# Block with convolution, spatial gating, causal attention and gated feed-forward

A Trainium2 kernel in Tile, and a series of changes to it. Each change is traced through the code, then its result is given.

The kernel splits fp32 operands into high and low F32R parts and forms each projection and feed-forward product with three matmuls in `mm3`. It projects the input in two halves of 1024 tokens, feeding a convolution branch, a gating branch and the q, k and v tensors kept in DRAM. A software-pipelined loop over `units` then computes causal attention, while generators in `ready` slip output projections between its steps. The feed-forward part works with seven block products per group: h blocks and down-projection weights sit in the pools `tha` and `thb`, and the combined activations pass through `s_d`. Tile dependencies, slot releases and the first-write order within each tag order the engines and DMAs.

## The inputs

The reference program's inputs, by name, type and shape:

~~~text
x: float32 [1, 2048, 1024]
g_mix: float32 [1, 1024]
w_in: float32 [1, 1024, 2560]
conv_w: float32 [1, 31, 256]
conv_b: float32 [1, 256]
conv_ln_g: float32 [1, 256]
conv_ln_b: float32 [1, 256]
sgu_ln_g: float32 [1, 256]
sgu_ln_b: float32 [1, 256]
sgu_w: float32 [1, 4, 128, 128]
sgu_b: float32 [1, 4, 128]
g_out: float32 [1, 1024]
w_out: float32 [1, 1024, 1024]
g_ffn: float32 [1, 1024]
w_up: float32 [1, 1024, 5632]
ffn_conv_w: float32 [1, 3, 5632]
ffn_conv_b: float32 [1, 5632]
w_down: float32 [1, 2816, 1024]
g_final: float32 [1024]
~~~

## The kernel

This version passes the check below. Parts that the changes do not touch are left out, as marked.

~~~python
from contextlib import ExitStack
import concourse.bass as bass
import concourse.tile as tile
from concourse import mybir
from concourse.masks import make_identity
from concourse._compat import with_exitstack
F32 = mybir.dt.float32
F32R = mybir.dt.float32r
AF = mybir.ActivationFunctionType
ALU = mybir.AluOpType
PSUM = bass.MemoryType.PSUM
DRAM = bass.MemoryType.DRAM
P = 128
EPS = 1e-6
@with_exitstack
def kernel_body(
    ctx: ExitStack,
    tc: tile.TileContext,
    x: bass.AP,
    g_mix: bass.AP,
    w_in: bass.AP,
    conv_w: bass.AP,
# ... lines 23 to 38 left out
):
    nc = tc.nc
    V, G, A, T = nc.vector, nc.gpsimd, nc.scalar, nc.tensor
    S, D = x.shape[1], x.shape[2]
    KD = D // P
    HALF = S // 2
    NTH = HALF // P
    CONV_K = conv_w.shape[1]
    HALO = CONV_K - 1
    D_FF = w_down.shape[1]
    NF = D_FF // P
    NPAIR = 4
    NKB = S // P
    NQ = S // 512
    KH = KD // 2
# ... lines 54 to 59 left out
    cpool = ctx.enter_context(tc.tile_pool(name="cpool", bufs=1))
    dpool = ctx.enter_context(tc.tile_pool(name="dpool", bufs=1, space=DRAM))
    qh_d = dpool.tile([NPAIR, P, S], F32R, tag="qh_d", name="qh_d")
    ql_d = dpool.tile([NPAIR, P, S], F32R, tag="ql_d", name="ql_d")
    kh_d = dpool.tile([NPAIR, P, S], F32R, tag="kh_d", name="kh_d")
    kl_d = dpool.tile([NPAIR, P, S], F32R, tag="kl_d", name="kl_d")
    v_d = dpool.tile([NKB, P, NPAIR * 256], F32R, tag="v_d", name="v_d")
    vr_d = dpool.tile([S + 1, NPAIR * P], F32, tag="vr_d", name="vr_d")
    yh_d = dpool.tile([8, P, S], F32R, tag="yh_d", name="yh_d")
    yl_d = dpool.tile([8, P, S], F32R, tag="yl_d", name="yl_d")
    x1_d = dpool.tile([NKB, P, D], F32, tag="x1_d", name="x1_d")
    NFH = NF // 2
    s_d = dpool.tile([2, 7, NFH, P, 512], F32, tag="s_d", name="s_d")
    wd_d = dpool.tile([4, P, NFH, 512], F32, tag="wd_d", name="wd_d")
    hc_d = dpool.tile([2, 7, 4, P, 512], F32, tag="hc_d", name="hc_d")
    def dma32(dst, src):
        nc.sync.dma_start(dst.bitcast(F32), src.bitcast(F32))
    ident = cpool.tile([P, P], F32, tag="ident", name="ident")
    mhalf = cpool.tile([P, 16], F32, tag="mhalf", name="mhalf")
    ones = cpool.tile([P, 1], F32, tag="ones", name="ones")
    vec1 = cpool.tile([P, 92], F32, tag="vec1", name="vec1")
    vec2 = cpool.tile([P, 176], F32, tag="vec2", name="vec2")
    vend = cpool.tile([P, NPAIR, NKB], F32, tag="vend", name="vend")
# ... lines 83 to 87 left out
    sgub_c = vec1[:, 88:92]
    def rstd(dst, ms, tmp):
        V.tensor_scalar(tmp, ms, EPS, None, op0=ALU.add)
        G.tensor_tensor(dst, tmp, mhalf[:, : ms.shape[-1]], op=ALU.pow)
    def mm3(ps, lh, ll, rh, rl, start, stop):
        T.matmul(ps, lh, rh, start=start, stop=False)
        T.matmul(ps, lh, rl, start=False, stop=False)
        T.matmul(ps, ll, rh, start=False, stop=stop)
    def split_pool(hi, lo, src):
        A.copy(hi, src)
        G.tensor_tensor(lo, src, hi, op=ALU.subtract)
    cl, cr = ExitStack(), ExitStack()
    def pool(stack, name, bufs, side="left", space=None):
        kw = {"space": space} if space is not None else {}
        return stack.enter_context(
            tc.tile_pool(name=name, bufs=bufs, side=side, reuse_waits="tile", **kw)
        )
# ... lines 105 to 116 left out
    wst_h = gp.tile([P, 4, P], F32R, tag="wst_h", name="wst_h")
    wst_l = gp.tile([P, 4, P], F32R, tag="wst_l", name="wst_l")
    glu = gp.tile([P, 2, HALO + HALF], F32, tag="glu", name="glu")
    lnc = [gp.tile([P, 256], F32, tag=f"ln{n}", name=f"ln{n}") for n in range(4)]
    clng, clnb, slng, slnb = lnc
    def constants():
# ... lines 123 to 125 left out
        z1 = bp.tile([1, NPAIR * P], F32, tag="b4", name="z1")
        V.memset(z1, 0.0)
        nc.sync.dma_start(vr_d[0:1], z1)
        r1 = bp.tile([92, P], F32, tag="b4", name="r1")
# ... lines 130 to 134 left out
        pt = bt.tile([P, 512], F32, tag="bt", name="pt1")
        T.transpose(pt[:, :92], r1, ident[:92, :92])
        V.tensor_copy(vec1, pt[:, :92])
    def ffn_constants():
        for h in range(2):
            r_ = bp.tile([88, P], F32, tag="b4", name="r_")
# ... lines 141 to 151 left out
            pt = bt.tile([P, 512], F32, tag="bt", name="pt2")
            T.transpose(pt[:, :88], r_, ident[:88, :88])
            V.tensor_copy(vec2[:, 88 * h : 88 * h + 88], pt[:, :88])
    def branch_constants():
        for t_, src in zip(lnc, (conv_ln_g, conv_ln_b, sgu_ln_g, sgu_ln_b)):
            nc.sync.dma_start(t_, src[0].partition_broadcast(P))
        wsr = bp.tile([P, 4, P], F32, tag="b4", name="wsr")
        nc.sync.dma_start(wsr, sgu_w[0].rearrange("h t s -> t h s"))
        wsm = bp.tile([P, 4, P], F32, tag="b4", name="wsm")
# ... lines 161 to 165 left out
        pt = bt.tile([P, 512], F32, tag="bt", name="ptw")
# ... lines 167 to 173 left out
    def load_x(hf, ch):
        hs = []
        for j in range(4):
            xi = xp.tile([P, D], F32, tag="xi", name="xi")
            nc.sync.dma_start(xi, xt[hf * NTH + ch * 4 + j])
            hs.append(xi)
        return hs
    def norm_x(hs):
        for xi in hs:
            junk = bp.tile([P, D], F32, tag="b4", name="junk")
            ms = sp.tile([P, 1], F32, tag="ms", name="ms")
            A.activation(junk, xi, AF.Square, scale=1.0 / 32.0, accum_out=ms)
            tm = sp.tile([P, 1], F32, tag="tm", name="tm")
            r = sp.tile([P, 1], F32, tag="r", name="r")
            rstd(r, ms, tm)
            V.tensor_scalar(xi, xi, r, None, op0=ALU.mult)
    def transpose_x(hs):
        hi = hp.tile([P, KD, 512], F32R, tag="hTh", name="hTh")
        lo = hp.tile([P, KD, 512], F32R, tag="hTl", name="hTl")
        for k in range(KD):
            pt = tp.tile([P, 512], F32, tag="tp", name="ptn")
# ... lines 195 to 204 left out
    def load_w(c0):
        his, los = [], []
        for j in range(KH):
            raw = rp.tile([P, 2, 512], F32, tag="raw", name="raw")
            nc.sync.dma_start(raw, w_in_r[:, 2 * j : 2 * j + 2, c0 : c0 + 512])
            wh = wp.tile([P, 2, 512], F32R, tag="wh", name="wh")
            wl = wp.tile([P, 2, 512], F32R, tag="wl", name="wl")
            split_pool(wh, wl, raw)
            his.append(wh)
            los.append(wl)
        return his, los
    def proj_t(w, ct, h):
        ps = pj.tile([P, 512], F32, tag="pj", name="pjt")
        cs = slice(ct * P, (ct + 1) * P)
        for k in range(KD):
            mm3(
                ps, w[0][k // 2][:, k % 2, cs], w[1][k // 2][:, k % 2, cs],
                h[0][:, k, :], h[1][:, k, :], k == 0, k == KD - 1,
            )
        return ps
    def proj_d(w, h, jj):
        ps = pj.tile([P, 512], F32, tag="pj", name="pjd")
        ts_ = slice(jj * P, (jj + 1) * P)
        for k in range(KD):
            mm3(
                ps, h[0][:, k, ts_], h[1][:, k, ts_],
                w[0][k // 2][:, k % 2, :], w[1][k // 2][:, k % 2, :],
                k == 0, k == KD - 1,
            )
        return ps
    def layernorm(dst, src, gb, bb, eng):
        mv = sp.tile([P, 4, 2], F32, tag="mv", name="mv")
        for j in range(4):
            st = sp.tile([P, 6], F32, tag="st", name="st")
            V.bn_stats(st, src[:, j, :])
            V.bn_aggr(mv[:, j, :], st)
        tm = sp.tile([P, 4], F32, tag="tm4", name="tm4")
        rs = sp.tile([P, 4], F32, tag="rs4", name="rs4")
# ... lines 243 to 254 left out
    def branch_rms(y):
        ms = sp.tile([P, 4], F32, tag="ms4", name="ms4")
        for j in range(4):
            jk = bp.tile([P, 256], F32, tag="jk", name="jk", bufs=1)
            A.activation(
                jk, y[:, j, :], AF.Square, scale=1.0 / 16.0, accum_out=ms[:, j : j + 1]
            )
        tm = sp.tile([P, 4], F32, tag="tm4", name="tm4b")
        rs = sp.tile([P, 4], F32, tag="rs4", name="rs4b")
        rstd(rs, ms, tm)
        for j in range(4):
            V.tensor_scalar(y[:, j, :], y[:, j, :], rs[:, j : j + 1], None, op0=ALU.mult)
    def store_t(src, row0, tok0):
        for t in range(2):
            pt = bt.tile([P, 512], F32, tag="bt", name="pst")
# ... lines 270 to 274 left out
            yh = ep.tile([P, 512], F32R, tag="eh", name="yh")
            yl = ep.tile([P, 512], F32R, tag="el", name="yl")
# ... lines 277 to 282 left out
    def conv_steps(cvs):
        for t in range(2):
            cv = gp.tile([P, HALF], F32, tag="cv", name="cv", bufs=2)
            cvs.append(cv)
            pc = cvp.tile([P, HALF], F32, tag="pc", name="pc")
# ... lines 288 to 299 left out
    def advance(gen, n):
        for _ in range(n):
            next(gen, None)
    def branch_a_tail(cvs, hf, q4):
        xc = bp.tile([P, 4, 256], F32, tag="b4", name="xc")
        for j2 in range(2):
            pt = bt.tile([P, 2, 256], F32, tag="bt", name="pta")
# ... lines 307 to 314 left out
        ya = bp.tile([P, 4, 256], F32, tag="b4", name="ya")
# ... lines 316 to 321 left out
    def branch_b_norm(uv):
        vn = uv[:, :, 256:512]
        layernorm(vn, vn, slng, slnb, G)
        vh = bp.tile([P, 4, 4, 64], F32R, tag="b4", name="vh")
        vl = bp.tile([P, 4, 4, 64], F32R, tag="b4", name="vl")
        vnv = vn.rearrange("p n (h d) -> p h n d", h=4)
        split_pool(vh, vl, vnv)
        return vh, vl
    def branch_b_tail(uv, vh, vl, hf, q4):
        yb = bp.tile([P, 4, 256], F32, tag="b4", name="yb")
        for h0 in (0, 2):
            pm = pj.tile([P, 2, 4, 64], F32, tag="pj", name="pm")
# ... lines 334 to 353 left out
    norm_x(xs)
    hT.append(transpose_x(xs))
    later = []
    def after(n, fn):
        later.append([n, fn])
    def tick():
        for e in list(later):
            e[0] -= 1
            if e[0] <= 0:
                later.remove(e)
                e[1]()
    def v_steps(vs, vp, n):
        G.tensor_tensor(vp, vp, vs, op=ALU.subtract)
        vt = ep.tile([P, NPAIR, 4, 64], F32R, tag="vt", name="vt", bufs=2)
        dv = vp.rearrange("p (a b d) -> p a b d", a=NPAIR, b=2)
        A.copy(vt[:, :, 0:4:3, :], dv)
        for b in range(2):
            G.tensor_tensor(
                vt[:, :, 1 + b, :], dv[:, :, b, :], vt[:, :, 3 * b, :],
                op=ALU.subtract,
            )
        dma32(v_d[n], vt.rearrange("p a b d -> p (a b d)"))
    for hf in range(2):
        for ch in range(2):
            for t in range(2):
                pg = proj_t(w, 2 + t, hT[ch])
                sg = ep.tile([P, 512], F32, tag="sg", name="sg", bufs=1)
                A.activation(sg, pg, AF.Sigmoid)
                pv = proj_t(w, t, hT[ch])
                V.tensor_tensor(
                    glu[:, t, HALO + ch * 512 : HALO + (ch + 1) * 512], pv, sg,
                    op=ALU.mult,
                )
                tick()
# ... lines 388 to 394 left out
        for q4 in range(2):
            uv = bp.tile([P, 4, 512], F32, tag="uv", name="uv", bufs=2)
            for j in range(4):
                ps = proj_d(w, hT[q4], j)
                A.activation(uv[:, j, :], ps, AF.Gelu)
                advance(conv, 2)
                tick()
            uvs.append((uv, *branch_b_norm(uv)))
        for c0, hd, ld in ((1536, kh_d, kl_d), (1024, qh_d, ql_d)):
            w = load_w(c0)
            for ct in range(NPAIR):
                for ch in range(2):
                    ps = proj_t(w, ct, hT[ch])
                    eh = ep.tile([P, 512], F32R, tag="eh", name="eh")
                    el = ep.tile([P, 512], F32R, tag="el", name="el")
                    A.copy(eh, ps)
                    V.tensor_tensor(el, ps, eh, op=ALU.subtract)
                    t0 = hf * HALF + ch * 512
                    dma32(hd[ct, :, t0 : t0 + 512], eh)
                    dma32(ld[ct, :, t0 : t0 + 512], el)
                    advance(conv, 2 if c0 == 1536 else 3)
                    tick()
                    if c0 == 1536 and ct in (0, 2) and ch == 1:
                        after(4, branch_b_tail(*uvs[ct // 2], hf, ct // 2))
        w = load_w(2048)
        nxt = []
        for j in range(NTH):
            if hf == 0 and j == 2:
                xs = load_x(1, 0)
                norm_x(xs)
            if hf == 0 and j == 4:
                nxt.append(transpose_x(xs))
                xs = load_x(1, 1)
                norm_x(xs)
            ps = proj_d(w, hT[j // 4], j % 4)
            n = hf * NTH + j
            vs = ep.tile([P, 512], F32, tag="eh", name="vs")
            vp = ep.tile([P, 512], F32, tag="el", name="vp")
# ... lines 433 to 444 left out
        if hf == 0:
            w = load_w(0)
            nxt.append(transpose_x(xs))
            hT = nxt
    def load_q(tiles, qs, pr):
        qA, qB = tiles
        t_s = slice(qs * 512, (qs + 1) * 512)
        dma32(qA[0:64], qh_d[pr, 0:64, t_s])
        dma32(qA[64:128], ql_d[pr, 0:64, t_s])
        dma32(qB[0:64], ql_d[pr, 64:128, t_s])
        dma32(qB[64:128], qh_d[pr, 64:128, t_s])
        return tiles
    def load_kv(tiles, kc, pr):
        kA, kB, lA, lB, vv = tiles
        k_s = slice(kc * 512, (kc + 1) * 512)
        for hd, th_, tl_ in ((0, kA, lA), (1, kB, lB)):
            hr = slice(64 * hd, 64 * hd + 64)
            for r in (slice(0, 64), slice(64, 128)):
                dma32(th_[r], kh_d[pr, hr, k_s])
                dma32(tl_[r], kl_d[pr, hr, k_s])
        dma32(
            vv,
            v_d[kc * 4 : kc * 4 + 4, :, pr * 256 : (pr + 1) * 256].rearrange(
                "n p c -> p n c"
            ),
        )
        return tiles
    pre = [
        xp.tile([P, D], F32R, tag="xi", name=f"pre{i}").rearrange("p (a c) -> p a c", a=2)
        for i in range(4)
    ]
    first_q = load_q((pre[0][:, 0, :], pre[0][:, 1, :]), 0, 0)
    first_kv = load_kv(
        (
            pre[1][:, 0, :], pre[1][:, 1, :], pre[2][:, 0, :], pre[2][:, 1, :],
            pre[3].rearrange("p a (n c) -> p (a n) c", c=256),
        ),
        0, 0,
    )
    while later:
        tick()
    cr.close()
    cr = ExitStack()
    kv = pool(cr, "kv", 2, "right")
    ap_ = pool(cr, "ap", 1, "right")
    tp2 = pool(cr, "tp2", 3, "right")
    co = ExitStack()
    opp = pool(co, "opp", 2, "right", space=PSUM)
    zp = pool(cr, "zp", 2, "right", space=PSUM)
    cl.close()
    cl = ExitStack()
    wo = pool(cl, "wo", 1)
    yc = pool(cl, "yc", 2)
    yb_ = pool(cl, "yb_", 2)
    xo = pool(cl, "xo", 2)
    atp = pool(cl, "atp", 2, space=PSUM)
    otp = pool(cl, "otp", 2, space=PSUM)
    mask = ap_.tile([P, 512], F32, tag="mask", name="mask")
    G.memset(mask[:, : 512 - P], 0.0)
    G.memset(mask[:, 512 - P :], 1.0)
    G.affine_select(
        out=mask[:, 512 - P :], in_=mask[:, 512 - P :], pattern=[[1, P]],
        compare_op=ALU.is_ge, fill=0.0, base=0, channel_multiplier=-1,
    )
    ch = ExitStack()
    wo0 = pool(ch, "wo0", 1)
    gffn_b = xo.tile([P, D], F32, tag="gffn_b", name="gffn_b", bufs=1)
    wo_h, wo_l = [], []
    def load_wo(f):
        raw = xo.tile([P, D], F32, tag="xo", name="rawo", bufs=3)
        nc.sync.dma_start(raw, w_out_r[f])
        pl = wo0 if f < 4 else wo
        wh = pl.tile([P, D], F32R, tag=f"woh{f}", name=f"woh{f}")
        wl = pl.tile([P, D], F32R, tag=f"wol{f}", name=f"wol{f}")
        split_pool(wh, wl, raw)
        wo_h.append(wh)
        wo_l.append(wl)
    def down_blocks():
        for f in range(NFH):
            r0 = xo.tile([P, D], F32, tag="wd0", name="wd0", bufs=1)
            r1 = xo.tile([P, D], F32, tag="wd1", name="wd1", bufs=1)
            nc.sync.dma_start(r0, w_down_r[f])
            nc.sync.dma_start(r1, w_down_r[NFH + f])
            b11, b12, b21, b22 = r0[:, 0:512], r0[:, 512:D], r1[:, 0:512], r1[:, 512:D]
            t3 = xo.tile([P, 512], F32, tag="t3", name="wd3", bufs=1)
            G.tensor_tensor(t3, b22, b12, op=ALU.subtract)
            G.tensor_tensor(b12, b12, b11, op=ALU.subtract)
            G.tensor_tensor(b22, b22, b12, op=ALU.subtract)
            G.tensor_tensor(b21, b21, b22, op=ALU.subtract)
            for i, t_ in enumerate((b12, b22, t3, b21)):
                nc.sync.dma_start(wd_d[i, :, f, :], t_)
            yield
    def store_blocks(n, he, ho, eng):
# ... lines 538 to 543 left out
        t3 = xo.tile([P, 512], F32, tag="t3", name="t3", bufs=1)
# ... lines 545 to 552 left out
    def load_y(n, g, kept):
        ts_ = slice(n * P, (n + 1) * P)
        t = [yb_.tile([P, 4, P], F32R, tag=n_, name=n_, bufs=4) for n_ in ("yh", "yl")]
        nf = 4 - len(kept)
        for y, src in zip(t, (yh_d, yl_d)):
            dma32(y[:, 0:nf], src[4 * g : 4 * g + nf, :, ts_].rearrange("f p t -> p f t"))
        return t
    def load_x1(n, g):
        x1 = xo.tile([P, D], F32, tag="xo", name="x1", bufs=3)
        nc.sync.dma_start(x1, x1_d[n] if g else xt[n])
        return x1
    def out_proj(qs, g, kept=()):
        even = None
        ys = [load_y(qs * 4, g, kept)]
        nxt = load_x1(qs * 4, g)
        ys.append(load_y(qs * 4 + 1, g, kept))
        for j in range(4):
            n = qs * 4 + j
            x1, (yh, yl) = nxt, ys.pop(0)
            for nh in range(2):
                cs = slice(nh * 512, (nh + 1) * 512)
                if nh == 0 and j < 2:
                    ys.append(load_y(n + 2, g, kept))
                if nh == 1 and j < 3:
                    nxt = load_x1(n + 1, g)
                ps = opp.tile([P, 512], F32, tag="opp", name="pab")
                for f in range(4):
                    if f < 4 - len(kept):
                        lh, ll = yh[:, f, :], yl[:, f, :]
                    else:
                        lh, ll = (t[:, j * P : (j + 1) * P] for t in kept[f - 4])
                    wh, wl = wo_h[4 * g + f], wo_l[4 * g + f]
                    mm3(ps, lh, ll, wh[:, cs], wl[:, cs], f == 0, f == 3)
                    if f < 3:
                        yield
                if g == 0:
                    V.tensor_tensor(x1[:, cs], ps, x1[:, cs], op=ALU.add)
                else:
                    V.scalar_tensor_tensor(
                        x1[:, cs], ps, rcs[qs][:, j : j + 1], x1[:, cs],
                        op0=ALU.mult, op1=ALU.add,
                    )
                if nh == 1:
                    nc.sync.dma_start(x1_d[n], x1)
                if nh == 1 and g == 1:
                    h = xo.tile([P, D], F32, tag="h", name="h")
                    ms = yb_.tile([P, 1], F32, tag="ms", name="ms2")
                    A.activation(h, x1, AF.Square, scale=1.0 / 32.0, accum_out=ms)
                    tm = yb_.tile([P, 1], F32, tag="tm", name="tm2")
                    r = yb_.tile([P, 1], F32, tag="r", name="r_ffn")
                    rstd(r, ms, tm)
                    if qs == NQ - 1:
                        V.scalar_tensor_tensor(
                            h, x1, r, gffn_b, op0=ALU.mult, op1=ALU.mult
                        )
                    else:
                        G.tensor_scalar(h, x1, r, 1.0, op0=ALU.mult, op1=ALU.mult)
                        G.tensor_tensor(h, h, gffn_b, op=ALU.mult)
                    if j % 2 == 0:
                        even = h
                    else:
                        store_blocks(n, even, h, V if qs == NQ - 1 else G)
                yield
    class Pair:
        def __init__(self, qs, pr):
            self.qs, self.pr = qs, pr
            self.carry = {}
            self.kv = {}
            if qs == 0 and pr == 0:
                self.q, self.kv[0] = first_q, first_kv
            else:
                qt = [kv.tile([P, 512], F32R, tag=n, name=n) for n in ("qA", "qB")]
                self.q = load_q(qt, qs, pr)
            self.po = None
    def front(p, kc, hd, j):
        if kc not in p.kv:
            kt = [
                kv.tile([P, 512], F32R, tag=n, name=n) for n in ("kA", "kB", "lA", "lB")
            ]
            kt.append(kv.tile([P, 4, 256], F32R, tag="vv", name="vv"))
            p.kv[kc] = load_kv(kt, kc, p.pr)
        kt, lt = p.kv[kc][hd], p.kv[kc][2 + hd]
        qt = p.q[hd]
# ... lines 636 to 638 left out
        pz = zp.tile([P, 512], F32, tag="zp", name="pz")
# ... lines 640 to 643 left out
        om = ap_.tile([P, 512], F32, tag="om", name="om", bufs=13)[:, :w_]
# ... lines 645 to 657 left out
    def transpose_a(p, kc, hd, b, a4):
        j0 = b if kc == p.qs else 0
        c_ = slice(j0 * P, 512)
        pt = atp.tile([P, 512], F32, tag="atp", name="pat")
# ... lines 662 to 665 left out
        ah = tp2.tile([P, 512], F32R, tag="ah", name="ah")
        al = tp2.tile([P, 512], F32R, tag="al", name="al")
        if b % 2:
            ar = tp2.tile([P, 512], F32, tag="ar", name="ar", bufs=2)
# ... lines 670 to 676 left out
    def times_v(p, kc, hd, b, ah, al, c_):
        if p.po is None:
            p.po = [otp.tile([P, 512], F32, tag="otp", name=f"po{h}") for h in range(2)]
        po = p.po[hd]
        vb = p.kv[kc][4][:, b, 128 * hd : 128 * hd + 128]
        first = kc == p.qs and b == 0
        T.matmul(po[:, c_], vb, ah[:, c_], start=first, stop=False)
        T.matmul(po[:, c_], vb, al[:, c_], start=False, stop=kc == 0 and b == 3)
    def finish_pair(p, sq):
        pr = p.pr
        yp = tp2.tile([P, 512], F32, tag="tmp", name="yp", bufs=2)
        tmp = tp2.tile([P, 512], F32, tag="tmp", name="tmp", bufs=2)
# ... lines 689 to 698 left out
        ych = yc.tile([P, 512], F32R, tag="ych", name="ych")
        ycl = yc.tile([P, 512], F32R, tag="ycl", name="ycl")
# ... lines 701 to 712 left out
    def load_vend():
        er = xo.tile([P, D], F32, tag="xo", name="er", bufs=3)[:NKB, 0 : NPAIR * P]
        nc.sync.dma_start(
            er, vr_d[1 : S + 1].rearrange("(n p) c -> n p c", p=P)[:, P - 1, :]
        )
        pe = opp.tile([P, 512], F32, tag="opp", name="pe")
        for a in range(NPAIR):
            T.transpose(
                pe[:, a * NKB : (a + 1) * NKB], er[:, a * P : (a + 1) * P],
                ident[:NKB, :NKB],
            )
        V.tensor_copy(
            vend.rearrange("p a n -> p (a n)"), pe[:, : NPAIR * NKB]
        )
    def rms_c(sq):
        pq = opp.tile([P, 512], F32, tag="opp", name="pq")
        for j in range(4):
            T.matmul(
                pq[:, j : j + 1], sq[:, j * P : (j + 1) * P], ones, start=True, stop=True
            )
        rc = yb_.tile([P, 4], F32, tag="rc", name="rc")
        rct = yb_.tile([P, 4], F32, tag="rct", name="rct")
        V.tensor_scalar(rct, pq[:, :4], 1.0 / 512.0, EPS, op0=ALU.mult, op1=ALU.add)
        G.tensor_tensor(rc, rct, mhalf[:, :4], op=ALU.pow)
        return rc
    first_blocks = []
    def stage_first():
        ch.close()
        hs = pool(ch, "hs", 1)
        for b in range(4):
            st = []
            for j in (0, 2):
                t_ = hs.tile([P, D], F32, tag=f"hs{b}{j}", name=f"hs{b}{j}")
                t_ = t_.rearrange("p (j c) -> p j c", j=2)
                nc.sync.dma_start(
                    t_, hc_d[0, b, j : j + 2].rearrange("j p c -> p j c")
                )
                st += [t_[:, 0, :], t_[:, 1, :]]
            first_blocks.append(st)
            yield
    units = [
        (qs, pr, kc, hd)
        for qs in range(NQ)
        for pr in range(NPAIR)
        for kc in range(qs, -1, -1)
        for hd in range(2)
    ]
    pairs = {}
    anchor = [None]
    sqs, rcs = {}, {}
    debt = 0.0
    LAG_T, LAG_V = 6, 8
    WO_0, WO_S = 2, 3
    FILL_0, RATE_0, RATE = 14, 1.8, 0.65
    NU = len(units)
    a4s, parts_t = {}, {}
    rms_at = {}
    ready = [out_proj(0, 0), out_proj(1, 0)]
    last_y = []
    wd_gen = down_blocks()
    for s_ in range(4 * NU + LAG_V):
        if s_ < 4 * NU:
            u, j = divmod(s_, 4)
            qs, pr, kc, hd = units[u]
            if (qs, pr) not in pairs:
                pairs[qs, pr] = Pair(qs, pr)
            a4s.setdefault(u, []).append(front(pairs[qs, pr], kc, hd, j))
            if s_ == 0:
                nc.sync.dma_start(gffn_b, g_ffn[0].partition_broadcast(P))
            if s_ == 6:
                load_vend()
            if WO_0 <= s_ < WO_0 + 8 * WO_S and (s_ - WO_0) % WO_S == 0:
                load_wo((s_ - WO_0) // WO_S)
        if s_ >= 40 and s_ % 20 == 0:
            next(wd_gen, None)
        if s_ in rms_at:
            qs = rms_at[s_]
            rcs[qs] = rms_c(sqs[qs])
            ready.append(out_proj(qs, 1))
            if qs == 0:
                ready += [out_proj(2, 0), out_proj(3, 0)]
            elif qs == 1:
                ready.append(stage_first())
        if FILL_0 <= s_ < 4 * NU:
            debt += RATE_0 if s_ < 32 else RATE
        while debt >= 1.0:
            debt -= 1.0
            with tc.issue_after(anchor[0].ins):
                while ready and next(ready[0], ready) is ready:
                    ready.pop(0)
        if 0 <= s_ - LAG_T < 4 * NU:
            u, b = divmod(s_ - LAG_T, 4)
            qs, pr, kc, hd = units[u]
            parts_t[u, b] = transpose_a(pairs[qs, pr], kc, hd, b, a4s[u])
        if 0 <= s_ - LAG_V < 4 * NU:
            u, b = divmod(s_ - LAG_V, 4)
            qs, pr, kc, hd = units[u]
            p = pairs[qs, pr]
            times_v(p, kc, hd, b, *parts_t.pop((u, b)))
            if kc == 0 and hd == 1 and b == 3:
                if pr == 0:
                    sqs[qs] = yb_.tile([P, 512], F32, tag="sq", name="sq", bufs=1)
                last_y = (last_y + [finish_pair(p, sqs[qs])])[-2:]
                if pr == NPAIR - 1:
                    rms_at[s_ + 3] = qs
    for gen in ready:
        for _ in gen:
            pass
    last = out_proj(NQ - 1, 1, last_y)
    next(last)
    rcs[NQ - 1] = rms_c(sqs[NQ - 1])
    cr.close()
    cr = ExitStack()
    wu = pool(cr, "wu", 8, "right")
    r3 = pool(cr, "r3", 2, "right")
    sm = pool(cr, "sm", 6, "right")
    s3 = pool(cr, "s3", 2, "right")
    halo = s3.tile([P, 2 * NF, 2], F32, tag="halo", name="halo", bufs=1)
    def small(dt=F32, nm="sm"):
        return sm.tile([P, 512], dt, tag="sm", name=nm)
    def raw_tile(i):
        return r3.tile([P, D], F32, tag=f"raw{i}", name=f"raw{i}")
    def v4(t):
        return t.rearrange("p (k c) -> p k c", k=4)
    def w_parts(src, nm):
        hi = wu.tile([P, KH, P], F32R, tag="wuh", name=f"wh{nm}")
        lo = wu.tile([P, KH, P], F32R, tag="wul", name=f"wl{nm}")
        split_pool(hi, lo, src)
        return hi, lo
    def up_weights(f):
        raw = []
        for s_ in range(2):
            r_ = raw_tile(s_).rearrange("p (k c) -> p k c", k=KD)
            c0 = s_ * D_FF + f * P
            nc.sync.dma_start(r_, w_up_r[:, :, c0 : c0 + P])
            raw.append(r_)
        a11, a12 = raw[0][:, 0:KH, :], raw[0][:, KH:KD, :]
        a21, a22 = raw[1][:, 0:KH, :], raw[1][:, KH:KD, :]
        s1, s2 = v4(small(nm="s1")), v4(small(nm="s2"))
        V.tensor_tensor(s1, a21, a22, op=ALU.add)
        V.tensor_tensor(s2, s1, a11, op=ALU.subtract)
        yield w_parts(a11, "11")
        yield w_parts(a12, "12")
# ... lines 856 to 862 left out
    def stage_h(hf, b, narrow):
        if narrow:
            st = [small(nm="hst") for _ in range(4)]
            for j in range(4):
                nc.sync.dma_start(st[j], hc_d[hf, b, j])
            return st
        st = []
        for j in (0, 2):
            t_ = wk.tile([P, 2 + HALF], F32, tag="wk", name="hst2")[:, :HALF]
            t_ = t_.rearrange("p (j c) -> p j c", j=2)
            nc.sync.dma_start(t_, hc_d[hf, b, j : j + 2].rearrange("j p c -> p j c"))
            st += [t_[:, 0, :], t_[:, 1, :]]
        return st
    up_parts = list(up_weights(0))
    first_blocks.append(stage_h(0, 4, True))
    for _ in last:
        pass
    ch.close()
    cl.close()
    co.close()
    cl = ExitStack()
    th = [pool(cl, "tha", 32), pool(cl, "thb", 24)]
    wk = pool(cl, "wk", 8)
    ups = pool(cl, "ups", 4, space=PSUM)
    cvp = pool(cl, "cvp", 2, space=PSUM)
    def bank(nm):
        return ups.tile([P, 512], F32, tag="ups", name=nm)
    def t_tile(i, nm):
        return th[i].tile([P, 512], F32R, tag="t", name=nm)
    def h_blocks(hf, first=()):
        staged = list(first)
        for b in range(7):
            while len(staged) < (b + 1 if hf == 1 and b < 4 else 7):
                staged.append(stage_h(hf, len(staged), len(staged) < 5))
            st = staged[b]
            parts = []
            for k in range(KH):
                pt = bank("pth")
                for j in range(4):
                    T.transpose(
                        pt[:, j * P : (j + 1) * P], st[j][:, k * P : (k + 1) * P], ident
                    )
                side = int(b >= 4) if hf == 0 else int(b < 3)
                hi, lo = t_tile(side, "thh"), t_tile(side, "thl")
                A.copy(hi, pt)
                V.tensor_tensor(lo, pt, hi, op=ALU.subtract)
                parts.append((hi, lo))
            yield parts
    def add(dst, ps, other):
        V.tensor_tensor(dst, ps, other, op=ALU.add)
        return dst
    def token_view(t, c):
        return t.rearrange("p (j c t) -> p j c t", c=2, t=P)[:, :, c, :]
    def up_quad(hf, f, parts, blocks, hook):
        us = []
        for s_ in range(2):
            u = wk.tile([P, 2 + HALF], F32, tag="wk", name=f"u{s_}")
            ft = s_ * NF + f
            if hf == 0:
                V.memset(u[:, 0:2], 0.0)
            else:
                V.tensor_copy(u[:, 0:2], halo[:, ft, :])
            us.append(u)
        ug = [token_view(us[0][:, 2:], c) for c in range(2)]
        uv = [token_view(us[1][:, 2:], c) for c in range(2)]
        def prod(i):
            ps = bank("prod")
            for k in range(KH):
                mm3(
                    ps, parts[i][0][:, k, :], parts[i][1][:, k, :],
                    blocks(i)[k][0], blocks(i)[k][1], k == 0, k == KH - 1,
                )
            hook()
            return ps
# ... lines 937 to 947 left out
        act = wk.tile([P, 2 + HALF], F32, tag="wk", name="act")[:, :HALF]
        for s_ in range(2):
# ... lines 950 to 952 left out
            cv = cvp.tile([P, HALF], F32, tag="cv", name=f"cv{s_}")
# ... lines 954 to 964 left out
    PRODUCTS = [
# ... lines 966 to 973 left out
    DIRECT = {"11": (0, 0), "21": (NFH, 0), "22": (NFH, 512)}
    COMBINED = {"1": 0, "2": 1, "3": 2, "4": 3}
    def down_weights(tb, side):
        for f0 in range(0, NFH, 2):
            n = min(2, NFH - f0)
            t_ = raw_tile(f0 // 2 % 2).rearrange("p (f c) -> p f c", f=2)[:, :n, :]
            if tb in DIRECT:
                r_, c0 = DIRECT[tb]
                src = w_down_r[r_ + f0 : r_ + f0 + n, :, c0 : c0 + 512]
                src = src.rearrange("f p c -> p f c")
            else:
                src = wd_d[COMBINED[tb], :, f0 : f0 + n, :]
            nc.sync.dma_start(t_, src)
            for i in range(n):
                hi, lo = t_tile(side, "dwh"), t_tile(side, "dwl")
                split_pool(hi, lo, t_[:, i, :])
                yield hi, lo
    def take(gen, dst, n):
        for _ in range(n):
            t_ = next(gen, None)
            if t_ is not None:
                dst.append(t_)
    def act_parts(hf, sb, m):
        parts = []
        for f0 in (0, 4, 8):
            n = min(4, NFH - f0)
            ar = v4(th[0].tile([P, 512], F32, tag="t", name="ar"))[:, :n, :]
            nc.sync.dma_start(
                ar,
                s_d[hf, sb, f0 : f0 + n, :, m * P : (m + 1) * P].rearrange(
                    "f p t -> p f t"
                ),
            )
            hi = wu.tile([P, KH, P], F32R, tag="wuh", name="sah")[:, :n, :]
            lo = wu.tile([P, KH, P], F32R, tag="wul", name="sal")[:, :n, :]
            A.copy(hi, ar)
            V.tensor_tensor(lo, ar, hi, op=ALU.subtract)
            parts += [(hi[:, i, :], lo[:, i, :]) for i in range(n)]
        return parts
    hgen = h_blocks(0, first_blocks)
    hblk = []
    for hf in range(2):
        def blocks(i):
            if i >= len(hblk):
                take(hgen, hblk, i + 1 - len(hblk))
            return hblk[i]
# ... lines 1020 to 1023 left out
        for qi, f in enumerate(order):
# ... lines 1025 to 1030 left out
                def hook():
                    take(d_gen, d_w, 2)
                    n_prod[0] += 1
                    if n_prod[0] == (3 if hf == 0 else 5):
                        first_parts.append(act_parts(hf, PRODUCTS[0][0], 0))
# ... lines 1036 to 1046 left out
            d_ = wk.tile([P, 2 + HALF], F32, tag="wk", name="d_")
# ... lines 1048 to 1050 left out
            V.tensor_tensor(s2, s1, a11, op=ALU.subtract)
            V.tensor_tensor(a11, a12, s2, op=ALU.subtract)
            for b, src in ((3, s1), (4, s2), (5, a21), (6, a11)):
                nc.sync.dma_start(
                    s_d[hf, b, f0].rearrange("p (j t) -> p j t", t=P), src
                )
        steps = [(pi, m) for pi in range(7) for m in range(4)]
        parts = first_parts.pop()
        acc = []
        for n in range(NTH):
            a_ = wk.tile([P, 2 + HALF], F32, tag="wk", name="acc")[:, :D]
            nc.sync.dma_start(a_, x1_d[hf * NTH + n])
            acc.append(a_)
        take(d_gen, d_w, NFH)
        up_gen, up_parts = None, []
        hblk = []
        for si, (pi, m) in enumerate(steps):
            if m == 0:
                wts, d_w = d_w, []
                if pi < 6:
                    d_gen = down_weights(PRODUCTS[pi + 1][1], (pi + 1 + hf) % 2)
                else:
                    d_gen = None
                    gfin = [
                        th[0].tile([P, 512], F32, tag="t", name="gfin") for _ in range(2)
                    ]
                    for c_ in range(2):
                        nc.sync.dma_start(
                            gfin[c_],
                            g_final[c_ * 512 : (c_ + 1) * 512].partition_broadcast(P),
                        )
# ... lines 1082 to 1084 left out
            sb, _, outs = PRODUCTS[pi]
            cur = parts
            if si + 1 < len(steps):
                parts = act_parts(hf, PRODUCTS[steps[si + 1][0]][0], steps[si + 1][1])
            if d_gen is not None:
                take(d_gen, d_w, 3)
            ps = bank("pd")
            for f in range(NFH):
                mm3(
# ... lines 1094 to 1104 left out
            for r_ in range(2):
                n = 2 * m + r_
                ms = s3.tile([P, 2], F32, tag="ms", name="msf")
# ... lines 1108 to 1112 left out
                tm = s3.tile([P, 1], F32, tag="tm", name="tmf")
                r = s3.tile([P, 1], F32, tag="r", name="rf")
# ... lines 1115 to 1126 left out
_INS = [
# ... lines 1128 to 1131 left out
_OUTS = [((1, 2048, 1024), "float32")]
def kernel(**inputs):
# ... lines 1134 to 1140 left out
    for name in _INS:
        a = _np.ascontiguousarray(inputs[name])
        arrays[f"in_{name}_dram"] = a
        args.append(
            nc.dram_tensor(
# ... lines 1146 to 1148 left out
    for i, (shape, dtype) in enumerate(_OUTS):
        dt = _mybir.dt.from_np(_np.dtype(dtype))
        args.append(nc.dram_tensor(f"out_{i}_dram", shape, dt, kind="ExternalOutput").ap())
# ... lines 1152 to 1157 left out
~~~

## The check

Each version is built for the chip and then run in the instruction-level simulator with its race detector on. The run must end, and the outputs must be finite and agree with the reference within bounds. A version can fail by a data race (a PSUM bank conflict among them), a semaphore race, a deadlock, NaN or inf, wrong values, a read of memory that it has not written, or a refusal by the build. The simulator fills memory that was never written with NaN and refuses most reads of bytes that still belong to an earlier tile. Tile gives a tile its slot at its first write; tiles of one tag take their slots in the order in which the code first writes them, while other ready work may be reordered; a deadlock over slots is found when the kernel is built.

## Change 1, to the kernel above

~~~diff
--- before.py
+++ after.py
@@ -596,11 +596,25 @@
                     nc.sync.dma_start(x1_d[n], x1)
                 if nh == 1 and g == 1:
                     h = xo.tile([P, D], F32, tag="h", name="h")
-                    ms = yb_.tile([P, 1], F32, tag="ms", name="ms2")
-                    A.activation(h, x1, AF.Square, scale=1.0 / 32.0, accum_out=ms)
+                    ms = yb_.tile([P, 2], F32, tag="ms", name="ms2")
                     tm = yb_.tile([P, 1], F32, tag="tm", name="tm2")
                     r = yb_.tile([P, 1], F32, tag="r", name="r_ffn")
-                    rstd(r, ms, tm)
+                    if qs == NQ - 1:
+                        for c in range(2):
+                            jk = otp.tile([P, 512], F32, tag="otp", name="jk2")
+                            A.activation(
+                                jk, x1[:, c * 512 : (c + 1) * 512], AF.Square,
+                                scale=1.0 / 32.0, accum_out=ms[:, c : c + 1],
+                            )
+                        V.tensor_scalar(
+                            tm, ms[:, 0:1], ms[:, 1:2], EPS, op0=ALU.add, op1=ALU.add
+                        )
+                        G.tensor_tensor(r, tm, mhalf[:, :1], op=ALU.pow)
+                    else:
+                        A.activation(
+                            h, x1, AF.Square, scale=1.0 / 32.0, accum_out=ms[:, 0:1]
+                        )
+                        rstd(r, ms[:, 0:1], tm)
                     if qs == NQ - 1:
                         V.scalar_tensor_tensor(
                             h, x1, r, gffn_b, op0=ALU.mult, op1=ALU.mult
@@ -828,6 +842,7 @@
     sm = pool(cr, "sm", 6, "right")
     s3 = pool(cr, "s3", 2, "right")
     halo = s3.tile([P, 2 * NF, 2], F32, tag="halo", name="halo", bufs=1)
+    thc = pool(cr, "thc", 8, "right")
     def small(dt=F32, nm="sm"):
         return sm.tile([P, 512], dt, tag="sm", name=nm)
     def raw_tile(i):
@@ -881,32 +896,37 @@
     cl.close()
     co.close()
     cl = ExitStack()
-    th = [pool(cl, "tha", 32), pool(cl, "thb", 24)]
+    th = [pool(cl, "tha", 24), pool(cl, "thb", 24)]
     wk = pool(cl, "wk", 8)
     ups = pool(cl, "ups", 4, space=PSUM)
     cvp = pool(cl, "cvp", 2, space=PSUM)
     def bank(nm):
         return ups.tile([P, 512], F32, tag="ups", name=nm)
-    def t_tile(i, nm):
-        return th[i].tile([P, 512], F32R, tag="t", name=nm)
+    turn = [0]
+    def t_tile(i, nm, dt=F32R):
+        pl = th[i]
+        if i == 0:
+            pl = thc if turn[0] % 32 < 8 else pl
+            turn[0] += 1
+        return pl.tile([P, 512], dt, tag="t", name=nm)
+    def h_parts(hf, b, st, k):
+        pt = bank("pth")
+        for j in range(4):
+            T.transpose(pt[:, j * P : (j + 1) * P], st[j][:, k * P : (k + 1) * P], ident)
+        side = int(b >= 4) if hf == 0 else int(b < 3)
+        hi, lo = t_tile(side, "thh"), t_tile(side, "thl")
+        A.copy(hi, pt)
+        V.tensor_tensor(lo, pt, hi, op=ALU.subtract)
+        return hi, lo
     def h_blocks(hf, first=()):
         staged = list(first)
         for b in range(7):
             while len(staged) < (b + 1 if hf == 1 and b < 4 else 7):
                 staged.append(stage_h(hf, len(staged), len(staged) < 5))
-            st = staged[b]
             parts = []
-            for k in range(KH):
-                pt = bank("pth")
-                for j in range(4):
-                    T.transpose(
-                        pt[:, j * P : (j + 1) * P], st[j][:, k * P : (k + 1) * P], ident
-                    )
-                side = int(b >= 4) if hf == 0 else int(b < 3)
-                hi, lo = t_tile(side, "thh"), t_tile(side, "thl")
-                A.copy(hi, pt)
-                V.tensor_tensor(lo, pt, hi, op=ALU.subtract)
-                parts.append((hi, lo))
+            with tc.high_priority(offset=400 if hf == 0 and b == 0 else 0):
+                for k in range(KH):
+                    parts.append(h_parts(hf, b, staged[b], k))
             yield parts
     def add(dst, ps, other):
         V.tensor_tensor(dst, ps, other, op=ALU.add)
@@ -997,7 +1017,7 @@
         parts = []
         for f0 in (0, 4, 8):
             n = min(4, NFH - f0)
-            ar = v4(th[0].tile([P, 512], F32, tag="t", name="ar"))[:, :n, :]
+            ar = v4(t_tile(0, "ar", F32))[:, :n, :]
             nc.sync.dma_start(
                 ar,
                 s_d[hf, sb, f0 : f0 + n, :, m * P : (m + 1) * P].rearrange(
@@ -1071,9 +1091,7 @@
                     d_gen = down_weights(PRODUCTS[pi + 1][1], (pi + 1 + hf) % 2)
                 else:
                     d_gen = None
-                    gfin = [
-                        th[0].tile([P, 512], F32, tag="t", name="gfin") for _ in range(2)
-                    ]
+                    gfin = [t_tile(0, "gfin", F32) for _ in range(2)]
                     for c_ in range(2):
                         nc.sync.dma_start(
                             gfin[c_],
~~~

The change alternates side-0 tiles, `gfin` included, between `thc` and a smaller `tha`, raises the first h block's priority, and squares the last quarter into `otp` tiles. Two things are to be checked: whether each slot that `turn` selects comes free without needing work behind the new tile, and whether the `jk2` tiles find free `otp` slots and both `ms` columns reach `tm`.

`t_tile(0, ...)` advances `turn`, and turns 0 to 7 of every 32 draw from `thc`. `vec2` holds 8 × 22 columns, so `NF` = 22 and a product has 22 weight tiles. In `hf` 0, products 0, 2, 4 and 6 are on side 0. Before `pi` 6 come 32 h tiles, 88 weights and 25 × 3 = 75 `ar` tiles: 195 turns. The `gfin` tiles are turns 195 and 196, remainders 3 and 4, both in `thc`.

`pi` 5 covers turns 161 to 194. Product 6's weights at 164–167 and 192–194 hold seven `thc` slots, and the first `gfin` takes the eighth. The second waits. Those weights are `wts` for all four `m`, and `gfin` is loaded once for all four. Step `m` 1 needs `ar` turns 197–199, behind the second `gfin` in the same full pool. `gfin` waits for `m` 3, and `m` 1 waits for `gfin`: deadlock.

The other place holds. The last `po` goes to `finish_pair` before `last` starts, and `V.tensor_scalar` adds both `ms` columns.

Verdict: it deadlocks.

Result: the version deadlocked.

~~~text
DeadlockException: Deadlock detected!
Tile hst2_18271 (needed by I-18272, InstDMACopy from kernel.py::888) is waiting for a slot of tag 'wk' of pool 'wk' (bufs=8); all of that tag's slots are held by acc_16144, acc_16146, acc_16148, acc_16150, acc_16152, acc_16154, acc_16156, acc_16158.
Tile gfin_17797 (needed by I-17799, InstDMACopy from kernel.py::1096) is waiting for a slot of tag 't' of pool 'thc' (bufs=8); all of that tag's slots are held by dwh_17540, dwh_17544, dwh_17755, dwl_17541, dwl_17545, dwl_17750, dwl_17756, gfin_17796.
Tile raw0_18602 (needed by I-18603, InstDMACopy from kernel.py::862) is waiting for a slot of tag 'raw0' (without tag= or offset=, a tile's tag is its name) of pool 'r3' (bufs=2); all of that tag's slots are held by raw0_17897, raw0_18374.
[cut]
~~~

## Change 2, to the kernel above

~~~diff
--- before.py
+++ after.py
@@ -769,7 +769,6 @@
     rms_at = {}
     ready = [out_proj(0, 0), out_proj(1, 0)]
     last_y = []
-    wd_gen = down_blocks()
     for s_ in range(4 * NU + LAG_V):
         if s_ < 4 * NU:
             u, j = divmod(s_, 4)
@@ -783,16 +782,12 @@
                 load_vend()
             if WO_0 <= s_ < WO_0 + 8 * WO_S and (s_ - WO_0) % WO_S == 0:
                 load_wo((s_ - WO_0) // WO_S)
-        if s_ >= 40 and s_ % 20 == 0:
-            next(wd_gen, None)
         if s_ in rms_at:
             qs = rms_at[s_]
             rcs[qs] = rms_c(sqs[qs])
             ready.append(out_proj(qs, 1))
-            if qs == 0:
-                ready += [out_proj(2, 0), out_proj(3, 0)]
-            elif qs == 1:
-                ready.append(stage_first())
+            if qs in (0, 2):
+                ready.append(out_proj(2 + qs // 2, 0))
         if FILL_0 <= s_ < 4 * NU:
             debt += RATE_0 if s_ < 32 else RATE
         while debt >= 1.0:
~~~

The change removes the calls that run `down_blocks` and `stage_first` from the attention loop and queues `out_proj(3, 0)` later. Two things are to be checked: whether every `wd_d` block that `down_weights` reads has been written, and whether entry `b` of `first_blocks`, as `h_blocks` receives it, is h block `b`.

`down_blocks` fills `wd_d` with `nc.sync.dma_start(wd_d[i, :, f, :], t_)`, four blocks for each `f`. It is a generator, so its body advances only through `next(wd_gen, None)`. The change deletes that call together with `wd_gen = down_blocks()`. `down_weights` still reads `wd_d[COMBINED[tb], :, f0 : f0 + n, :]` for every `tb` outside `DIRECT`, which names three blocks for seven products. The first such DMA takes 128 × 2 × 512 elements, and every one is the NaN that fills unwritten memory.

`first_blocks` was filled by `stage_first` with blocks 0 to 3. Now it is empty when `first_blocks.append(stage_h(0, 4, True))` comes, so entry 0 is block 4. `h_blocks` then appends from `len(staged)` = 1, which gives blocks 4, 1, 2, 3, 4, 5, 6. Block 0 is missing and product 0 multiplies the wrong data. That fault is real, but its numbers are finite and show only when the outputs are compared. The read of `wd_d` is met first and stops on NaN.

Verdict: it produces NaN or inf.

Result: the version produced NaN or inf.

~~~text
NonfiniteError: wd_d_70 has 131072 nan elements, 100%
~~~

## Change 3, to the kernel above

~~~diff
--- before.py
+++ after.py
@@ -596,11 +596,25 @@
                     nc.sync.dma_start(x1_d[n], x1)
                 if nh == 1 and g == 1:
                     h = xo.tile([P, D], F32, tag="h", name="h")
-                    ms = yb_.tile([P, 1], F32, tag="ms", name="ms2")
-                    A.activation(h, x1, AF.Square, scale=1.0 / 32.0, accum_out=ms)
+                    ms = yb_.tile([P, 2], F32, tag="ms", name="ms2")
                     tm = yb_.tile([P, 1], F32, tag="tm", name="tm2")
                     r = yb_.tile([P, 1], F32, tag="r", name="r_ffn")
-                    rstd(r, ms, tm)
+                    if qs == NQ - 1:
+                        for c in range(2):
+                            jk = otp.tile([P, 512], F32, tag="otp", name="jk2")
+                            A.activation(
+                                jk, x1[:, c * 512 : (c + 1) * 512], AF.Square,
+                                scale=1.0 / 32.0, accum_out=ms[:, c : c + 1],
+                            )
+                        V.tensor_scalar(
+                            tm, ms[:, 0:1], ms[:, 1:2], EPS, op0=ALU.add, op1=ALU.add
+                        )
+                        G.tensor_tensor(r, tm, mhalf[:, :1], op=ALU.pow)
+                    else:
+                        A.activation(
+                            h, x1, AF.Square, scale=1.0 / 32.0, accum_out=ms[:, 0:1]
+                        )
+                        rstd(r, ms[:, 0:1], tm)
                     if qs == NQ - 1:
                         V.scalar_tensor_tensor(
                             h, x1, r, gffn_b, op0=ALU.mult, op1=ALU.mult
@@ -828,6 +842,7 @@
     sm = pool(cr, "sm", 6, "right")
     s3 = pool(cr, "s3", 2, "right")
     halo = s3.tile([P, 2 * NF, 2], F32, tag="halo", name="halo", bufs=1)
+    thc = pool(cr, "thc", 8, "right")
     def small(dt=F32, nm="sm"):
         return sm.tile([P, 512], dt, tag="sm", name=nm)
     def raw_tile(i):
@@ -881,32 +896,37 @@
     cl.close()
     co.close()
     cl = ExitStack()
-    th = [pool(cl, "tha", 32), pool(cl, "thb", 24)]
+    th = [pool(cl, "tha", 24), pool(cl, "thb", 24)]
     wk = pool(cl, "wk", 8)
     ups = pool(cl, "ups", 4, space=PSUM)
     cvp = pool(cl, "cvp", 2, space=PSUM)
     def bank(nm):
         return ups.tile([P, 512], F32, tag="ups", name=nm)
-    def t_tile(i, nm):
-        return th[i].tile([P, 512], F32R, tag="t", name=nm)
+    turn = [0]
+    def t_tile(i, nm, dt=F32R):
+        pl = th[i]
+        if i == 0:
+            pl = thc if turn[0] % 32 < 8 else pl
+            turn[0] += 1
+        return pl.tile([P, 512], dt, tag="t", name=nm)
+    def h_parts(hf, b, st, k):
+        pt = bank("pth")
+        for j in range(4):
+            T.transpose(pt[:, j * P : (j + 1) * P], st[j][:, k * P : (k + 1) * P], ident)
+        side = int(b >= 4) if hf == 0 else int(b < 3)
+        hi, lo = t_tile(side, "thh"), t_tile(side, "thl")
+        A.copy(hi, pt)
+        V.tensor_tensor(lo, pt, hi, op=ALU.subtract)
+        return hi, lo
     def h_blocks(hf, first=()):
         staged = list(first)
         for b in range(7):
             while len(staged) < (b + 1 if hf == 1 and b < 4 else 7):
                 staged.append(stage_h(hf, len(staged), len(staged) < 5))
-            st = staged[b]
             parts = []
-            for k in range(KH):
-                pt = bank("pth")
-                for j in range(4):
-                    T.transpose(
-                        pt[:, j * P : (j + 1) * P], st[j][:, k * P : (k + 1) * P], ident
-                    )
-                side = int(b >= 4) if hf == 0 else int(b < 3)
-                hi, lo = t_tile(side, "thh"), t_tile(side, "thl")
-                A.copy(hi, pt)
-                V.tensor_tensor(lo, pt, hi, op=ALU.subtract)
-                parts.append((hi, lo))
+            with tc.high_priority(offset=400 if hf == 0 and b == 0 else 0):
+                for k in range(KH):
+                    parts.append(h_parts(hf, b, staged[b], k))
             yield parts
     def add(dst, ps, other):
         V.tensor_tensor(dst, ps, other, op=ALU.add)
@@ -997,7 +1017,7 @@
         parts = []
         for f0 in (0, 4, 8):
             n = min(4, NFH - f0)
-            ar = v4(th[0].tile([P, 512], F32, tag="t", name="ar"))[:, :n, :]
+            ar = v4(t_tile(0, "ar", F32))[:, :n, :]
             nc.sync.dma_start(
                 ar,
                 s_d[hf, sb, f0 : f0 + n, :, m * P : (m + 1) * P].rearrange(
~~~

The change alternates `t_tile` side-0 tiles between `thc` and a smaller `tha`, leaves `gfin` on `th[0]`, raises the first h block's priority, and squares the last quarter into `otp` tiles. Two things are to be checked: whether `tha` and `thc` always free the slot chosen by `turn`, with `gfin` uncounted, and whether `jk2` gets `otp` slots no longer held by `po`.

Turns 0 to 7 of each 32 draw from `thc`, so a half's 32 consecutive side-0 h tiles take exactly 8 and 24 slots. `NFH` is 11, so a product has 22 weights. Counting `ar` tiles between them, the side-0 products keep 8, 4, 5 and 7 weights in `thc` for `hf` 0, and 5, 6 and 6 for `hf` 1. One product keeps at most 18 weights in `tha`; in `pi` 6 of `hf` 0 `tha` must hold 15 plus two `gfin`, of 24.

Below eight, at least one `thc` slot remains, and each `ar` frees its slot after `A.copy` and the subtraction. Product 0's eight are turns 32–39, the weights of `f` 0 to 3. Turns 64 and 65 are the `m` 3 `ar` tiles for `f` 4 to 10, while turn 63, for `f` 0 to 3, is in `tha`. Its matmuls are those weights' last readers, so slots come free.

The last `po` reaches `finish_pair` before `last` begins. The `jk2` tiles then cycle through two `otp` banks, each released after its own activation, and `otp` closes after `last`. `V.tensor_scalar` sums both `ms` columns.

Verdict: it passes the check.

Result: the version passed the check.
